# A change to a kernel

A Trainium2 kernel in raw Bass. Each change is traced through the code before it is run; then its result is given, and at the end why.

## The inputs

From the reference program:

~~~python
D_MODEL = 2048
BATCH = 1
SEQ = 256
DEPTH = 2
N_A = DEPTH // 2
N_B = DEPTH - N_A
POOL_WINDOWS = (2, 4, 8, 16)
N_POOL_GROUPS = len(POOL_WINDOWS)
POOL_GROUP = D_MODEL // N_POOL_GROUPS
N_HEADS = 16
QK_NOPE_DIM = 128
QK_ROPE_DIM = 64
QK_DIM = QK_NOPE_DIM + QK_ROPE_DIM
V_DIM = 128
Q_LORA_RANK = 512
KV_LORA_RANK = 512
ROPE_BASE = 10000.0
ATTN_SCALE = 1.0 / math.sqrt(QK_DIM)
Q_BLOCK = 128
FFN_MULT = 256
D_FF = ((8 * D_MODEL + 3 * FFN_MULT - 1) // (3 * FFN_MULT)) * FFN_MULT
NORM_EPS = 1e-6
POS_OFFSET_MAX = 4096
kernel_name = "yoco_pool_mla_hybrid"
_drawn_inputs = setup_inputs
def setup_inputs(seed: int = 0) -> dict:
    key = jax.random.key(seed)
    ks = jax.random.split(key, 24)
    f32 = jnp.float32
    def dense(k, shape, fan_in):
        return jax.random.normal(k, shape, f32) * (fan_in ** -0.5)
    def gain(k, shape):
        return 1.0 + 0.05 * jax.random.normal(k, shape, f32)
    x = jax.random.normal(ks[0], (BATCH, SEQ, D_MODEL), f32)
    positions = (jax.random.randint(ks[1], (BATCH, 1), 0, POS_OFFSET_MAX, dtype=jnp.int32)
                 + jnp.arange(SEQ, dtype=jnp.int32)[None, :])
    return {
        "x": x,
        "positions": positions,
        "pool_norm": gain(ks[2], (N_A, D_MODEL)),
        "pool_w": dense(ks[3], (N_A, N_POOL_GROUPS, POOL_GROUP, POOL_GROUP), POOL_GROUP),
        "pool_scale": gain(ks[4], (N_A, D_MODEL)),
        "kv_in_norm": gain(ks[5], (D_MODEL,)),
        "w_kv_a": dense(ks[6], (D_MODEL, KV_LORA_RANK + QK_ROPE_DIM), D_MODEL),
        "kv_latent_norm": gain(ks[7], (KV_LORA_RANK,)),
        "w_kv_b": dense(ks[8], (KV_LORA_RANK, N_HEADS * (QK_NOPE_DIM + V_DIM)), KV_LORA_RANK),
        "attn_norm": gain(ks[9], (N_B, D_MODEL)),
        "w_q_a": dense(ks[10], (N_B, D_MODEL, Q_LORA_RANK), D_MODEL),
        "q_latent_norm": gain(ks[11], (N_B, Q_LORA_RANK)),
        "w_q_b": dense(ks[12], (N_B, Q_LORA_RANK, N_HEADS * QK_DIM), Q_LORA_RANK),
        "w_o": dense(ks[13], (N_B, N_HEADS * V_DIM, D_MODEL), N_HEADS * V_DIM),
        "ffn_norm": gain(ks[14], (DEPTH, D_MODEL)),
        "w_gate": dense(ks[15], (DEPTH, D_MODEL, D_FF), D_MODEL),
        "w_up": dense(ks[16], (DEPTH, D_MODEL, D_FF), D_MODEL),
        "w_down": dense(ks[17], (DEPTH, D_FF, D_MODEL), D_FF),
        "final_norm": gain(ks[18], (D_MODEL,)),
    }
def setup_inputs(seed=0):
    import zlib
    import numpy as np
    out = dict(_drawn_inputs(seed))
    spreads = {}
    factors = {'kv_in_norm': 5.579, 'kv_latent_norm': 5.946, 'attn_norm': 8.0, 'q_latent_norm': 8.0}
    for name, (base, spread) in spreads.items():
        noise = np.random.default_rng([zlib.crc32(name.encode()), seed]).standard_normal(out[name].shape)
        drawn = base * np.exp(spread * noise) if base else spread * noise
        out[name] = __import__('jax').numpy.asarray(drawn.astype(out[name].dtype))
    for name, factor in factors.items():
        out[name] = (out[name] * factor).astype(out[name].dtype)
    return out
~~~

## The kernel

This version passes the check below. Parts that the changes do not touch are left out, as marked.

~~~python
from contextlib import ExitStack
import numpy as np
import concourse.bass as bass
from concourse import mybir
F32 = mybir.dt.float32
F32R = mybir.dt.float32r
I32 = mybir.dt.int32
ALU = mybir.AluOpType
ACT = mybir.ActivationFunctionType
P = 128
SEQ = 256
D_MODEL = 2048
# ... lines 13 to 15 left out
NOPE, ROPE, V_DIM = 128, 64, 128
# ... lines 17 to 19 left out
DT = D_MODEL // P
# ... lines 21 to 23 left out
GT = DT // GROUPS
# ... lines 25 to 27 left out
WEIGHT_SLOTS = 8
SPLIT_SLOTS = 4
TILES = 8
DTILES = FH // 2
COLS = 4 * P
LAST = D_MODEL // COLS
# ... lines 34 to 40 stand in the diff
C_FREQ = C_MASK + 2 * P
C_SIGN = C_FREQ + 1
C_COLS = C_SIGN + 1
SPILL = P + PAD
BAND_IN = SPILL + P
B_FIRST, B_SECOND, B_LOW, B_COLS = 0, SEQ, SEQ + P, SEQ + P + PAD
G_POOL, G_SCALE, G_KV, G_ATTN, G_FFN0, G_FFN1, G_FINAL, G_LKV, G_LQ, G_COLS = (
    0, DT, 2 * DT, 3 * DT, 4 * DT, 5 * DT, 6 * DT, 7 * DT, 7 * DT + LT, 7 * DT + 2 * LT)
def chunk_plan():
    chunks, tiles, c, t = {}, {}, 0, 0
    for name, nc_, nt in (
# ... lines 52 to 55 left out
        ("up2", 4 * FH, 2 * FH), ("down2", 2 * DT, DT), ("up3", 4 * FH, 2 * FH), ("down3", 2 * LAST_DT, LAST_DT), ("last", LAST_CHUNKS, 2),
# ... lines 57 to 59 left out
    chunks["end"] = c
    return chunks, tiles
CHUNK, TILE = chunk_plan()
# ... lines 63 to 65 left out
def chunk_elems(n):
    for ph in ("down0", "down1", "down2", "down3"):
        if CHUNK[ph] <= n < CHUNK[ph] + 2 * (LAST_DT if ph == "down3" else DT):
# ... lines 69 to 76 left out
def trunk(nc, xT, positions, consts, bands, gains, pool_w, w_kv_a, w_k_pe, w_q_a, w_kv_k, w_kv_v, w_q_nope, w_q_pe,
          w_o, w_gate, w_up, w_down, w_last, final_gain, out):
    with ExitStack() as ctx:
        def sem(name):
            return ctx.enter_context(nc.semaphore(name))
# ... lines 82 to 85 left out
        w_hi = sb("w_hi", [P, SPLIT_SLOTS, DTILES * P], F32R)
        w_lo = sb("w_lo", [P, SPLIT_SLOTS, DTILES * P], F32R)
        const = sb("const", [P, C_COLS])
        gain = sb("gain", [P, G_COLS, 1])
        ones = sb("ones", [P, P])
        eps = sb("eps", [P, 1])
# ... lines 92 to 101 left out
        KB = 1024
        region_at = nc.sbuf_base
        sb("region", [P, 80 * KB // 4])
        scratch_at = nc.sbuf_base
        sb("scratch", [P, (9 * KB + 64) // 4])
        def at(name, shape, dt, offset):
            return nc.alloc_sbuf_tensor_at(name, shape, dt, offset=offset)
        xg = at("xg", [P, DT, 2 * SEQ], F32R, region_at)
        act = at("act", [P, FH, 2 * SEQ], F32R, region_at + 32 * KB)
        pool_at = region_at + 32 * KB
        x_square = at("x_square", [P, DT, SEQ], F32, pool_at)
        z = at("z", [P, 2, 2, 2, GT * P], F32R, pool_at)
        x_pool = at("x_pool", [P, DT, SEQ], F32, pool_at + 16 * KB)
        band_in = at("band_in", [P, GROUPS, BAND_IN], F32, pool_at + 32 * KB)
        band = at("band", [P, GROUPS, B_COLS], F32R, pool_at + 38 * KB)
        tok_root = at("tok_root", [P, 2, 1], F32, scratch_at)
        tok_rstd = at("tok_rstd", [P, 2, 1], F32, scratch_at + 64)
        xk = at("xk", [P, DT, 2 * SEQ], F32R, region_at + 32 * KB)
        latent = at("latent", [P, 2, LT, 2 * SEQ], F32R, region_at + 64 * KB)
        lat_raw = at("lat_raw", [P, LT, SEQ], F32, scratch_at)
        lat_rstd = at("lat_rstd", [P, SEQ], F32, scratch_at + 6 * KB)
        lat_square = at("lat_square", [P, 2, SEQ], F32, scratch_at + 4 * KB)
        key_raw = at("key_raw", [P, SEQ], F32, scratch_at + 7 * KB)
        k_buf = at("k_buf", [P, 2, 2, 2 * SEQ], F32R, region_at)
        q_buf = at("q_buf", [P, 2, 2, 2 * SEQ], F32R, region_at + 8 * KB)
        v_buf = at("v_buf", [P, 2, 2, 2, 2 * V_DIM], F32R, region_at + 16 * KB)
        qpe_buf = at("qpe_buf", [P, 2, 2, SEQ], F32R, region_at + 24 * KB)
        kpe = at("kpe", [P, 3, SEQ], F32R, region_at + 28 * KB)
        heads = at("heads", [P, HG, 2, 2 * SEQ], F32R, region_at + 32 * KB)
        prob = at("prob", [P, 2, 3 * P], F32, scratch_at)
        probT = at("probT", [P, 2, 2, 3 * P], F32R, scratch_at + 3 * KB)
# ... lines 133 to 139 stand in the diff
        def square_of(t):
            return (cross, sums)[t % 4 // 2][:, t % 2, :]
        def product_bank(g, s):
# ... lines 143 to 148 stand in the diff
        SCORES, HEADS_OUT, STATS = 4, 6, 7
        x_landed = [sem(f"x_landed{q}") for q in range(4)]
        x_part = [sem(f"x_part{q}") for q in range(2)]
        w_part = [sem(f"w_part{q}") for q in range(2)]
        const_landed = sem("const_landed")
        gain_landed = sem("gain_landed")
# ... lines 155 to 157 left out
        chunks_used = sem("chunks_used")
        evacuated = sem("evacuated")
# ... lines 160 to 204 left out
        probT_hi = sem("probT_hi")
        probT_split = sem("probT_split")
        head_ready = sem("head_ready")
        head_hi = sem("head_hi")
        head_split = sem("head_split")
        turned = sem("turned")
# ... lines 211 to 216 stand in the diff
        y_gained = sem("y_gained")
        y_done_v = sem("y_done_v")
        y_done_a = sem("y_done_a")
        stored = sem("stored")
        v_step = sem("v_step")
        p_step = sem("p_step")
# ... lines 223 to 225 left out
        UPS = ("up0", "up1", "up2", "up3")
        DOWNS = ("down0", "down1", "down2", "down3")
        @block.sync
        def _(sp):
            def load(n, src, i=None):
                before = n - WEIGHT_SLOTS
                if before >= CHUNK["up0"]:
                    sp.wait_ge(lo_ready, plus(made(before), i, BODY))
                elif before >= 0:
                    sp.wait_ge(chunks_used, before + 1)
                sp.dma_start(raw[:, n % WEIGHT_SLOTS, 0:chunk_elems(n)], src).then_inc(landed[n % WEIGHT_SLOTS], 16)
            def load_x(first, last, done):
                sp.dma_start(x[:, first:last, :], xT[:, first:last, :]).then_inc(done, 16)
            def load_part(c, j, done):
                cols = slice(j * GT * P, (j + 1) * GT * P)
                sp.dma_start(raw[:, c, cols], pool_w[c][:, cols]).then_inc(done, 16)
            def load_bands(k, groups):
                sp.dma_start(band_in[:, groups, :], bands[:, groups, :]).then_inc(band_landed[k], 16)
            sp.dma_start(gain[:, :, :], gains).then_inc(gain_landed, 16)
# ... lines 245 to 256 left out
            load_bands(0, slice(0, 1))
            load(4, pool_w[4])
            load_bands(1, slice(1, GROUPS))
            for c in range(5, 2 * GROUPS):
                load(c, pool_w[c])
            sp.dma_start(const[:, :], consts).then_inc(const_landed, 16)
            sp.dma_start(pos_i[:, :], positions.partition_broadcast(P)).then_inc(pos_landed, 16)
            def ffn(layer, half):
                up, down = UPS[2 * layer + half], DOWNS[2 * layer + half]
                def up_body(b, i=None):
                    for c in range(BODY * b, BODY * (b + 1)):
                        of_up, part = c % 4 // 2, c % 2
                        if half == 0 and c < 4:
                            of_up, part = part, of_up
                        w = w_up if of_up else w_gate
                        row = ((layer * 2 + half) * FH + c // 4) * 2 + part
                        load(CHUNK[up] + c, w[plus(row, i, 4)], i)
                peel = 1 - half
                for b in range(peel):
                    up_body(b)
                with sp.Fori(0, FH // 2 - peel) as i:
                    up_body(peel, i)
                tiles = LAST_DT if (layer, half) == (1, 1) else DT
                with sp.Fori(0, tiles // 4) as i:
                    for c in range(BODY):
                        load(CHUNK[down] + c, w_down[plus((layer * 2 + half) * DT * 2 + c, i, BODY)], i)
# ... lines 283 to 288 left out
            for c in range(2):
                n = CHUNK["kpe"] + c
                sp.wait_ge(lo_ready, made(n - WEIGHT_SLOTS))
                sp.dma_start(raw[:, n % WEIGHT_SLOTS, 0:TILES * ROPE], w_k_pe[c]).then_inc(
                    landed[n % WEIGHT_SLOTS], 16)
            with sp.Fori(0, HG // 2) as i:
# ... lines 295 to 297 left out
            with sp.Fori(0, DT // 4) as i:
                for c in range(BODY):
                    load(CHUNK["wo"] + c, w_o[plus(2 * (c % 4) + c // 4, i, BODY)], i)
            ffn(1, 0)
            ffn(1, 1)
# ... lines 303 to 313 stand in the diff
                s = n % SPLIT_SLOTS
                pe.matmul(ps[:, bank, :], w_hi[:, s, j * P:(j + 1) * P], moving, start=start, stop=False)
                return pe.matmul(ps[:, bank, 0:SEQ], w_lo[:, s, j * P:(j + 1) * P], moving[:, 0:SEQ],
                                 start=False, stop=stop)
            def product_one(n, j, bank, moving, start, stop):
                s = n % SPLIT_SLOTS
                dst = ps[:, bank, 0:SEQ]
                pe.matmul(dst, w_hi[:, s, j * P:(j + 1) * P], moving[:, 0:SEQ], start=start, stop=False)
                pe.matmul(dst, w_hi[:, s, j * P:(j + 1) * P], moving[:, SEQ:], start=False, stop=False)
                return pe.matmul(dst, w_lo[:, s, j * P:(j + 1) * P], moving[:, 0:SEQ], start=False, stop=stop)
            def bank_free(t, i=None, per=0):
                if t >= 4:
                    pe.wait_ge(evacuated, plus(t - 3, i, per))
            def long_tile(n, t, operand, kts, i=None, per=0, each=None, product=product3):
                for c in range(2):
# ... lines 329 to 336 left out
                    mm.then_inc(chunks_used, 1)
            def first_tiles(n, t, xg_before, chunks=range(4)):
                for c in chunks:
                    half, m = c // 2, c % 2
                    pe.wait_ge(lo_ready, made(n + c))
                    if half == 0:
                        if t == TILE["up0"]:
                            pe.wait_ge(evacuated, GT + m + 1)
                        else:
                            bank_free(t + m)
                    for j in range(TILES):
                        kt = half * TILES + j
# ... lines 349 to 351 left out
                    mm.then_inc(chunks_used, 1)
# ... lines 353 to 360 left out
            def pool_product(g, half):
                c = 2 * g + half
                for j in range(2):
                    kt = 2 * half + j
# ... lines 365 to 371 left out
                mm.then_inc(chunks_used, 1)
# ... lines 373 to 378 left out
            def mix(g):
                pe.wait_ge(z_ready, 2 * g + 2)
                for j in range(GT):
                    t = GT * g + j
                    if t >= 4 and t not in (12, 13):
                        pe.wait_ge(evacuated, t - 3)
                    bank = mix_bank(t)
# ... lines 386 to 409 left out
            def ffn(layer, half, xg_before, stats):
                p = 2 * layer + half
                n0, t0 = CHUNK[UPS[p]], TILE[UPS[p]]
# ... lines 413 to 427 left out
                n0, t0 = CHUNK[DOWNS[p]], TILE[DOWNS[p]]
                if p == 3:
                    return
                long_tile(n0, t0, act, DTILES, each=lambda kt: pe.wait_ge(act_ready, p * FH + kt + 1))
# ... lines 432 to 457 left out
            def key_part(g, i=None):
# ... lines 459 to 464 left out
                mm.then_inc(chunks_used, 1)
            def value_part(g, i=None):
# ... lines 467 to 469 left out
                for m in range(2):
                    bank_free(t + m, i, 16)
                    dst = ps[:, (t + m) % 4, 0:2 * V_DIM]
                    for kt in range(LT):
                        wh = w_hi[:, s, kt * 2 * V_DIM:(kt + 1) * 2 * V_DIM]
                        wl = w_lo[:, s, kt * 2 * V_DIM:(kt + 1) * 2 * V_DIM]
# ... lines 476 to 480 left out
                mm.then_inc(chunks_used, 1)
            def query_rope_part(g, i=None):
# ... lines 483 to 487 left out
                mm.then_inc(chunks_used, 1)
            def query_part(g, i=None):
# ... lines 490 to 495 left out
                mm.then_inc(chunks_used, 1)
            def scores(g, hh, i=None):
                b = g % 2
                if hh == 0:
                    pe.wait_ge(evacuated, plus(TILE["heads"] + 8 * g + 6, i, 16))
# ... lines 501 to 505 left out
                bank = ps[:, SCORES + hh, :]
                first, k_both = slice(0, P), k_buf[:, b, hh, :].rearrange("p (o t) -> p o t", o=2)
# ... lines 508 to 511 left out
                dst, cols = bank[:, P:3 * P], slice(P, SEQ)
# ... lines 513 to 517 left out
                both = qpe_buf[:, b, hh, cols]
# ... lines 519 to 527 left out
            def head_output(g, hh, i=None):
                b = g % 2
                if hh == 0:
                    pe.wait_ge(evacuated, plus(TILE["heads"] + 8 * g + 8, i, 16))
# ... lines 532 to 534 left out
                for kt in range(2):
                    v_hi = v_buf[:, b, kt, 0, hh * V_DIM:(hh + 1) * V_DIM]
                    v_lo = v_buf[:, b, kt, 1, hh * V_DIM:(hh + 1) * V_DIM]
                    cols = slice(0, 2 * P) if kt == 0 else slice(2 * P, 3 * P)
                    dst = ps[:, HEADS_OUT + hh, kt * P:SEQ]
# ... lines 540 to 543 left out
            def wo_part(c, i=None, each=None):
                n, t = CHUNK["wo"] + c, TILE["wo"] + 4 * (c // BODY) + c % 4
                half = c // 4 % 2
                pe.wait_ge(lo_ready, plus(made(n), i, BODY))
                if half == 0:
                    bank_free(t, i, 4)
                for j in range(TILES):
                    kt = half * TILES + j
# ... lines 552 to 554 left out
                mm.then_inc(chunks_used, 1)
# ... lines 556 to 596 left out
            ffn(1, 1, None, None)
            def turn(q, bank):
                for s in range(2):
                    for j in range(COLS // P):
                        mm = pe.transpose(ps[:, bank + s, j * P:(j + 1) * P],
                                          x[:, q * COLS // P + j, s * P:(s + 1) * P], const[:, C_IDENT:C_IDENT + P])
# ... lines 603 to 622 stand in the diff
                          each=(lambda kt: pe.wait_ge(act_ready, 3 * FH + kt + 1)) if d == 0 else None)
                if d in (4, 8):
# ... lines 625 to 637 stand in the diff
            for c in range(both, LAST_CHUNKS):
# ... lines 639 to 646 stand in the diff
                if n >= CHUNK["end"]:
                    return
                e = chunk_elems(n)
                src = raw[:, n % WEIGHT_SLOTS, 0:e]
                if CHUNK["kpe"] <= n < CHUNK["kpe"] + 2:
                    src = raw[:, n % WEIGHT_SLOTS, 0:TILES * ROPE].rearrange("p (k o c) -> p k o c", k=TILES, o=1)
                    src = src.broadcast_to([P, TILES, 2, ROPE])
                sc.wait_ge(landed[n % WEIGHT_SLOTS], plus(16 * (n // WEIGHT_SLOTS + 1), i, 16))
                if n >= CHUNK["up0"] + SPLIT_SLOTS:
                    sc.wait_ge(chunks_used, plus(n - SPLIT_SLOTS + 1, i, BODY))
                dst = w_hi[:, n % SPLIT_SLOTS, 0:e]
                if CHUNK["kpe"] <= n < CHUNK["kpe"] + 2:
                    dst = dst.rearrange("p (k o c) -> p k o c", k=TILES, o=2)
                nc.scalar.activation(dst, src, ACT.Copy).then_inc(hi_ready, 1)
            def root_of(k, features):
# ... lines 662 to 664 left out
                nc.scalar.activation(root[:, :], ps[:, STATS, 0:SEQ], ACT.Sqrt, bias=eps[:, :],
                                     scale=1.0 / features).then_inc(root_ready, 1)
            def gained(t, tile_count, col, dst, i=None, per=0):
                sc.wait_ge(evacuated, plus(tile_count, i, per))
                nc.scalar.activation(dst[:, plus(t, i, per), 0:SEQ], x[:, plus(t, i, per), :], ACT.Identity,
                                     scale=gain[:, plus(col + t, i, per), :]).then_inc(xg_hi, 1)
            sc.wait_ge(init_ready, INIT)
            nc.scalar.activation(stat[:, 0, 7:8], eps[:, :], ACT.Sqrt)
# ... lines 673 to 677 left out
            def quarter_square(q):
                sc.wait_ge(x_landed[q], 16)
                nc.scalar.activation(x_square[:, 4 * q:4 * q + 4, :], x[:, 4 * q:4 * q + 4, :],
                                     ACT.Square).then_inc(squares_ready, 1)
            def product_hi(g):
                sc.wait_ge(chunks_used, 2 * g + 2)
# ... lines 684 to 688 left out
            def group_gained(g):
                for t in range(GT * g, GT * g + GT):
                    gained(t, TILE["pool"] + t + 1, G_FFN0, xg)
            def group_squares(g):
                for t in range(GT * g, GT * g + GT):
                    if t >= 4:
                        sc.wait_ge(squares_added, t - 3)
                    nc.scalar.activation(square_of(t), x[:, t, :], ACT.Square).then_inc(square_made, 1)
# ... lines 697 to 706 left out
            nc.scalar.activation(tok_root[:, :, :], ps[:, 0:2, 0:1], ACT.Sqrt, bias=eps[:, :],
                                 scale=1.0 / D_MODEL).then_inc(root_ready, 1)
# ... lines 709 to 717 left out
            def ffn_tile(p, f, splits, i=None):
                n, t = CHUNK[UPS[p]] + 4 * f, TILE[UPS[p]] + 2 * f
                bank = t % 4
                sc.wait_ge(chunks_used, plus(n + 4, i, BODY))
                nc.scalar.activation(cross[:, :, :], ps[:, bank:bank + 2, SEQ:], ACT.Copy).then_inc(cross_ready, 1)
# ... lines 723 to 768 left out
            def lat_pair(name, m):
                n, t = CHUNK[name] + 2 * m, TILE[name] + m
                sc.wait_ge(chunks_used, n + 4)
                sc.wait_ge(evacuated, t)
                nc.scalar.activation(cross[:, :, :], ps[:, t % 4:t % 4 + 2, SEQ:], ACT.Copy).then_inc(cross_ready, 1)
            def lat_split(which, number, col):
                for t in range(LT):
                    if t % 2 == 0:
                        sc.wait_ge(lat_scaled, 2 * number + t // 2 + 1)
                    nc.scalar.activation(latent[:, which, t, 0:SEQ], lat_raw[:, t, :], ACT.Identity,
                                         scale=gain[:, col + t, :]).then_inc(lat_hi, 1)
# ... lines 780 to 804 left out
            def swap_halves(dst, src, done):
                for q in range(4):
                    nc.scalar.activation(dst[32 * q:32 * q + 32, :], src[32 * (q ^ 1):32 * (q ^ 1) + 32, :],
                                         ACT.Copy).then_inc(done, 1)
# ... lines 809 to 812 left out
            def pair_hi(g, part, dst, i):
                n, t = CHUNK["heads"] + 4 * g + part, TILE["heads"] + 8 * g + 2 * part
                sc.wait_ge(chunks_used, plus(n + 1, i, BODY))
                nc.scalar.activation(dst[:, g % 2, :, 0:SEQ], ps[:, t % 4:t % 4 + 2, 0:SEQ],
                                     ACT.Copy).then_inc(pair_hi_ready, 1)
            def value_hi(g, i):
                n, t = CHUNK["heads"] + 4 * g + 3, TILE["heads"] + 8 * g + 6
                sc.wait_ge(chunks_used, plus(n + 1, i, BODY))
                nc.scalar.activation(v_buf[:, g % 2, :, 0, :], ps[:, t % 4:t % 4 + 2, 0:2 * V_DIM],
                                     ACT.Copy).then_inc(value_hi_ready, 1)
            def rope_swap(g, i):
                n, t = CHUNK["heads"] + 4 * g, TILE["heads"] + 8 * g
                sc.wait_ge(chunks_used, plus(n + 1, i, BODY))
# ... lines 826 to 840 left out
            def exps(g, hh, i):
                sc.wait_ge(max_ready, plus(4 * g + 2 * hh + 1, i, 8))
                nc.scalar.activation(prob[:, hh, P:], prob[:, hh, P:], ACT.Exp, bias=stat[:, hh, 3:4],
                                     accum_out=stat[:, hh, 5:6]).then_inc(exp_ready, 1)
                sc.wait_ge(max_ready, plus(4 * g + 2 * hh + 2, i, 8))
                nc.scalar.activation(prob[:, hh, 0:P], prob[:, hh, 0:P], ACT.Exp, bias=stat[:, hh, 2:3],
                                     accum_out=stat[:, hh, 4:5]).then_inc(exp_ready, 1)
            def slot(g, i=None):
# ... lines 849 to 855 left out
                if g == 0:
                    pair_hi(0, 1, q_buf, None)
                    sc.wait_ge(evacuated, TILE["kpe"] + 2)
# ... lines 859 to 880 left out
            nc.scalar.activation(key_raw[:, 0:1], eps[:, :], ACT.Exp)
# ... lines 882 to 887 left out
            n1, t1 = CHUNK["wo"], TILE["wo"]
# ... lines 889 to 902 left out
            for c in range(4, BODY):
                wo(c)
            with sc.Fori(0, DT // 4 - 1) as i:
                for c in range(BODY, 2 * BODY):
                    wo(c, i)
# ... lines 908 to 917 stand in the diff
                    last_square(q, s)
            n1 = CHUNK["down3"]
            for c in range(2 * LAST_DT + LAST_CHUNKS):
                split(n1 + c + SPLIT_SLOTS)
                if c in (9, 17):
                    turned_squares(c // 8 - 1)
                if c == 2 * LAST_DT + 1:
                    turned_squares(LAST - 2)
# ... lines 926 to 942 stand in the diff
        @block.vector
        def _(ve):
            steps = [0, None, 0]
            def begun(ins):
                steps[0] += 1
# ... lines 948 to 961 left out
            def split(n, i=None):
                if n >= CHUNK["end"]:
                    return
                e = chunk_elems(n)
                src, hi, lo = raw[:, n % WEIGHT_SLOTS, 0:e], w_hi[:, n % SPLIT_SLOTS, 0:e], w_lo[:, n % SPLIT_SLOTS, 0:e]
                if CHUNK["kpe"] <= n < CHUNK["kpe"] + 2:
                    src = raw[:, n % WEIGHT_SLOTS, 0:TILES * ROPE].rearrange("p (k o c) -> p k o c", k=TILES, o=1)
                    src = src.broadcast_to([P, TILES, 2, ROPE])
                    hi = hi.rearrange("p (k o c) -> p k o c", k=TILES, o=2)
                    lo = lo.rearrange("p (k o c) -> p k o c", k=TILES, o=2)
                ve.wait_ge(hi_ready, plus(made(n), i, BODY))
                nc.vector.tensor_tensor(lo, src, hi.bitcast(F32), ALU.subtract).then_inc(lo_ready, 1)
# ... lines 974 to 977 left out
            def gained(t, col, dst, number, i=None, per=0):
                ve.wait_ge(xg_hi, plus(number, i, per))
                nc.vector.scalar_tensor_tensor(
                    dst[:, plus(t, i, per), SEQ:], x[:, plus(t, i, per), :], gain[:, plus(col + t, i, per), :],
                    dst[:, plus(t, i, per), 0:SEQ].bitcast(F32), ALU.mult, ALU.subtract).then_inc(xg_ready, 1)
            def rope_angles():
                step(nc.vector.tensor_copy(turns[:, :], pos_i[:, :]))
                step(nc.vector.tensor_scalar(angle[:, :], turns[:, :], const[:, C_FREQ:C_FREQ + 1], None, ALU.mult))
                magic = 1.5 * 2.0 ** 23
                step(nc.vector.tensor_scalar(turns[:, :], angle[:, :], 1.0 / (2.0 * np.pi), None, ALU.mult))
                step(nc.vector.tensor_scalar(turns[:, :], turns[:, :], magic, None, ALU.add))
                step(nc.vector.tensor_scalar(turns[:, :], turns[:, :], -magic, None, ALU.add))
                rest = 2.0 * np.pi
                for part in range(5):
                    e = np.floor(np.log2(rest)) - 7
                    c = float(np.floor(rest / 2.0 ** e) * 2.0 ** e) if part < 4 else float(np.float32(rest))
                    rest -= c
                    step(nc.vector.scalar_tensor_tensor(angle[:, :], turns[:, :], -c, angle[:, :], ALU.mult, ALU.add))
                pi_low = 3.1415925
                step(nc.vector.tensor_scalar(angle[:, :], angle[:, :], pi_low, -pi_low, ALU.min, ALU.max))
                step(nc.vector.scalar_tensor_tensor(turns[:, :], angle[:, :], -1.0, angle[:, :], ALU.mult, ALU.max))
                nc.vector.tensor_scalar(turns[:, :], turns[:, :], -1.0, float(np.pi / 2), ALU.mult,
                                        ALU.add).then_inc(angle_ready, 1)
# ... lines 1001 to 1014 left out
            def product_lo(g):
                for s in range(2):
                    ve.wait_ge(z_hi, 2 * g + s + 1)
                    nc.vector.scalar_tensor_tensor(
                        z[:, g % 2, s, 1, :], ps[:, product_bank(g, s), :], tok_rstd[:, s, :],
                        z[:, g % 2, s, 0, :].bitcast(F32), ALU.mult, ALU.subtract).then_inc(z_ready, 1)
            def pool_out(t):
                ve.wait_ge(mixed, t + 1)
                nc.vector.scalar_tensor_tensor(x[:, t, :], ps[:, mix_bank(t), 0:SEQ], gain[:, G_SCALE + t, :],
                                               x[:, t, :], ALU.mult, ALU.add).then_inc(evacuated, 1)
# ... lines 1025 to 1034 left out
            def ffn_tile(p, f, splits, i=None):
                t = TILE[UPS[p]] + 2 * f
                bank = t % 4
                ve.wait_ge(cross_ready, plus(crossed[0] + f + 1, i, 2))
                nc.vector.tensor_tensor(sums[:, :, :], ps[:, bank:bank + 2, 0:SEQ], cross[:, :, :],
                                        ALU.add).then_inc(evacuated, 2)
                ve.wait_ge(evacuated, plus(t + 2, i, 4))
                r = rstd[:, :].rearrange("p (o t) -> p o t", o=1).broadcast_to([P, 2, SEQ])
                nc.vector.tensor_tensor(sums[:, :, :], sums[:, :, :], r, ALU.mult).then_inc(sums_ready, 1)
                splits[0]()
                ve.wait_ge(gate_ready, plus(p * FH + f + 1, i, 2))
                nc.vector.tensor_tensor(product[:, :], gate_act[:, :], sums[:, 1, :], ALU.mult).then_inc(product_ready, 1)
# ... lines 1047 to 1052 left out
            def into_x(t, d, used, i=None, per=0):
                b = t % 4
                xd = x[:, plus(d, i, per), :]
                ve.wait_ge(chunks_used, plus(used, i, BODY))
                step(nc.vector.tensor_tensor(xd, ps[:, b, 0:SEQ], xd, ALU.add))
                nc.vector.tensor_tensor(xd, ps[:, b, SEQ:], xd, ALU.add).then_inc(evacuated, 1)
# ... lines 1059 to 1098 left out
            def lat_add(name, m):
# ... lines 1100 to 1104 left out
                nc.vector.tensor_tensor(sums[:, :, :], ps[:, t % 4:t % 4 + 2, 0:SEQ], cross[:, :, :],
                                        ALU.add).then_inc(evacuated, 2)
                ve.wait_ge(evacuated, t + 2)
            def lat_scale(m):
                r = rstd[:, :].rearrange("p (o t) -> p o t", o=1).broadcast_to([P, 2, SEQ])
                nc.vector.tensor_tensor(lat_raw[:, m:m + 2, :], sums[:, :, :], r, ALU.mult).then_inc(lat_sum, 1)
# ... lines 1111 to 1114 left out
            def lat_norm(which, number, col, beside=(lambda: None, lambda: None)):
                r = lat_rstd[:, :].rearrange("p (o t) -> p o t", o=1).broadcast_to([P, 2, SEQ])
                for m in (0, 2):
                    nc.vector.tensor_tensor(lat_raw[:, m:m + 2, :], lat_raw[:, m:m + 2, :], r,
                                            ALU.mult).then_inc(lat_scaled, 1)
                    beside[m // 2]()
                for t in range(LT):
                    ve.wait_ge(lat_hi, number * LT + t + 1)
                    nc.vector.scalar_tensor_tensor(
                        latent[:, which, t, SEQ:], lat_raw[:, t, :], gain[:, col + t, :],
                        latent[:, which, t, 0:SEQ].bitcast(F32), ALU.mult, ALU.subtract).then_inc(lat_ready, 1)
# ... lines 1126 to 1157 left out
            nc.vector.tensor_tensor(lat_square[:, 0, :], lat_square[:, 0, :], lat_square[:, 1, :],
                                    ALU.add).then_inc(pair_squared, 1)
            split(n0 + 15 + SPLIT_SLOTS)
            lat_rstd_of(1)
            def key_scale():
                ve.wait_ge(chunks_used, CHUNK["kpe"] + 2)
                nc.vector.tensor_tensor(key_raw[:, :], ps[:, TILE["kpe"] % 4, 0:SEQ], rstd[:, :],
                                        ALU.mult).then_inc(evacuated, 2)
# ... lines 1166 to 1171 left out
            def pair_lo(g, part, dst, i):
                t = TILE["heads"] + 8 * g + 2 * part
                ve.wait_ge(pair_hi_ready, plus(2 * g + part, i, 4))
                nc.vector.tensor_tensor(dst[:, g % 2, :, SEQ:], ps[:, t % 4:t % 4 + 2, 0:SEQ],
                                        dst[:, g % 2, :, 0:SEQ].bitcast(F32), ALU.subtract).then_inc(evacuated, 2)
            def value_lo(g, i):
                t = TILE["heads"] + 8 * g + 6
                ve.wait_ge(value_hi_ready, plus(g + 1, i, 2))
                nc.vector.tensor_tensor(v_buf[:, g % 2, :, 1, :], ps[:, t % 4:t % 4 + 2, 0:2 * V_DIM],
                                        v_buf[:, g % 2, :, 0, :].bitcast(F32), ALU.subtract).then_inc(evacuated, 2)
            def rope_cos(g, i):
                t = TILE["heads"] + 8 * g
# ... lines 1184 to 1186 left out
                nc.vector.tensor_tensor(gate_act[:, :], ps[:, t % 4, 0:SEQ], cos[:, :], ALU.mult).then_inc(evacuated, 2)
            def rope_lo(g, i):
                ve.wait_ge(query_rope_hi, plus(g + 1, i, 2))
                a, b = slice(0, 64), slice(64, P)
# ... lines 1191 to 1203 left out
            def row_max(g, hh, i):
                ve.wait_ge(scores_ready, plus(2 * g + hh + 1, i, 4))
                scored, first, second = ps[:, SCORES + hh, :], prob[:, hh, 0:P], prob[:, hh, P:]
                begun(nc.vector.tensor_tensor(first, scored[:, 3 * P:], const[:, C_MASK + P:C_MASK + 2 * P], ALU.add))
                begun(nc.vector.tensor_tensor_reduce(second, scored[:, P:3 * P], const[:, C_MASK:C_MASK + 2 * P],
                                                     ATTN_SCALE, -3.0e38, ALU.add, ALU.max, stat[:, hh, 1:2]))
                settled()
                nc.vector.tensor_scalar(stat[:, hh, 3:4], stat[:, hh, 1:2], -1.0, None, ALU.mult).then_inc(max_ready, 1)
                step(nc.vector.tensor_tensor_reduce(first, scored[:, 0:P], first, ATTN_SCALE, -3.0e38, ALU.add,
                                                    ALU.max, stat[:, hh, 0:1]))
                nc.vector.tensor_scalar(stat[:, hh, 2:3], stat[:, hh, 0:1], -1.0, None, ALU.mult).then_inc(max_ready, 1)
            def normalise(g, hh, i):
                ve.wait_ge(exp_ready, plus(4 * g + 2 * hh + 2, i, 8))
                step(nc.vector.reciprocal(stat[:, hh, 6:8], stat[:, hh, 4:6]))
                nc.vector.tensor_scalar(prob[:, hh, 0:P], prob[:, hh, 0:P], stat[:, hh, 6:7], None,
                                        ALU.mult).then_inc(prob_ready, 1)
                nc.vector.tensor_scalar(prob[:, hh, P:], prob[:, hh, P:], stat[:, hh, 7:8], None,
                                        ALU.mult).then_inc(prob_ready, 1)
            lat_norm(KV, 1, G_LKV, beside=(key_scale, lambda: None))
            def slot(g, i=None):
# ... lines 1224 to 1229 left out
                    split(n + SPLIT_SLOTS)
                    pair_lo(0, 2, k_buf, None)
                    rope_lo(0, None)
                    key_lo()
                    split(n + 1 + SPLIT_SLOTS)
                else:
# ... lines 1236 to 1247 stand in the diff
                    probT_lo_half(g - 1, i)
                split(n + 2 + SPLIT_SLOTS, i)
                value_lo(g, i)
                split(n + 3 + SPLIT_SLOTS, i)
            slot(0)
            slot(1)
# ... lines 1254 to 1256 left out
            n1, t1 = CHUNK["wo"], TILE["wo"]
            heads_lo_half(HG - 2, None)
            split(n1 + SPLIT_SLOTS)
            row_max(HG - 1, 0, None)
            row_max(HG - 1, 1, None)
# ... lines 1262 to 1272 left out
                split(n1 + c + SPLIT_SLOTS, i)
                if c // 4 % 2:
                    gained(d, G_FFN1, xg, 3 * DT + d + 1, i, 4)
            for c in range(4, BODY):
                wo(c)
            loop(DT // 4 - 1, 4, lambda i: [wo(c, i) for c in range(BODY, 2 * BODY)])
            ffn(1, 0, 6, None)
            ffn(1, 1, None, None)
            def last_gain(q, s):
                ve.wait_ge(last_squared, 2 * q + s + 1)
                cols = slice(q * COLS, (q + 1) * COLS)
                nc.vector.tensor_tensor(y[:, s, cols], ps[:, last_bank(q, s), :], gain_row[:, cols],
                                        ALU.mult).then_inc(y_gained, 1)
            n1, t1 = CHUNK["down3"], TILE["down3"]
            ve.wait_ge(row_landed, 16)
            for c in range(2 * LAST_DT + LAST_CHUNKS):
                if c % 2 == 1 and c < 2 * LAST_DT:
                    into_x(t1 + c // 2, c // 2, n1 + c + 1)
                split(n1 + c + SPLIT_SLOTS)
                if c in (9, 17):
                    last_gain(c // 8 - 1, 0)
                    last_gain(c // 8 - 1, 1)
# ... lines 1295 to 1313 stand in the diff
        @block.gpsimd
        def _(gp):
            steps = [0, None, 0]
            def step(ins):
                steps[0] += 1
                ins.then_inc(p_step, 1)
                gp.wait_ge(p_step, plus(steps[0], steps[1], steps[2]))
            for ap, value in ((ones[:, :], 1.0), (eps[:, :], EPS), (band[:, :, :].bitcast(F32), 0.0),
# ... lines 1322 to 1324 left out
            for k, groups in enumerate((slice(0, 1), slice(1, GROUPS))):
# ... lines 1326 to 1334 left out
            def add_square(k, src, d, i=None):
                step(nc.gpsimd.tensor_tensor(square[:, :], src, src, ALU.mult))
                nc.gpsimd.tensor_tensor(square_sum[:, :], square_sum[:, :], square[:, :],
                                        ALU.add).then_inc(squares_added, 1)
# ... lines 1339 to 1342 left out
            def stream_squares(k, phase):
                start_sum(k)
                def tile(d, i=None):
                    gp.wait_ge(evacuated, plus(TILE[phase] + d + 1, i, 4))
# ... lines 1347 to 1360 left out
            def split(n):
                gp.wait_ge(hi_ready, made(n))
                e, s = chunk_elems(n), n % SPLIT_SLOTS
                nc.gpsimd.tensor_tensor(w_lo[:, s, 0:e], raw[:, n % WEIGHT_SLOTS, 0:e], w_hi[:, s, 0:e].bitcast(F32),
                                        ALU.subtract).then_inc(lo_ready, 1)
            start_sum(1)
            for t in range(DT):
                gp.wait_ge(square_made, t + 1)
                nc.gpsimd.tensor_tensor(square_sum[:, :], square_sum[:, :], square_of(t),
                                        ALU.add).then_inc(squares_added, 1)
# ... lines 1371 to 1373 left out
            gp.wait_ge(chunks_used, CHUNK["kva"])
# ... lines 1375 to 1379 left out
            gp.wait_ge(evacuated, TILE["heads"] + 2)
            step(nc.gpsimd.tensor_tensor(cross[:, 0, :], cross[:, 0, :], sin[:, :], ALU.mult))
            nc.gpsimd.tensor_tensor(gate_act[:, :], gate_act[:, :], cross[:, 0, :], ALU.add).then_inc(rope_done, 1)
# ... lines 1383 to 1385 left out
            nc.gpsimd.tensor_tensor(key_raw[:, :], key_raw[:, :], product[:, :], ALU.add).then_inc(key_turned, 1)
            def rotate(g, i=None):
                gp.wait_ge(evacuated, plus(TILE["heads"] + 8 * g + 2, i, 16))
                step(nc.gpsimd.tensor_tensor(cross[:, g % 2, :], cross[:, g % 2, :], sin[:, :], ALU.mult))
                nc.gpsimd.tensor_tensor(gate_act[:, :], gate_act[:, :], cross[:, g % 2, :],
                                        ALU.add).then_inc(rope_done, 1)
# ... lines 1392 to 1399 left out
def shape_constants():
    c = np.zeros((P, C_COLS), np.float32)
    c[:, C_IDENT:C_IDENT + P] = np.eye(P)
    row, col = np.arange(P)[:, None], np.arange(P)[None, :]
    c[:, C_MASK + P:C_MASK + 2 * P] = np.where(col <= row, 0.0, -1.0e30)
    half = ROPE // 2
# ... lines 1406 to 1463 left out
~~~

## The check

Each version is built for the chip and then run in the instruction-level simulator with its race detector on. The run must end, and the outputs must be finite and agree with the reference within bounds. A version can fail by a data race, a semaphore race, a deadlock, NaN or inf, wrong values, a read of memory that it has not written, or a refusal by the build. The simulator fills memory that was never written with NaN and refuses most reads of bytes that still belong to an earlier tile.

## Change 1, to the kernel above

~~~diff
--- before.py
+++ after.py
@@ -34,7 +34,8 @@
 LAST_DT = DT - COLS // P
 KPC = 2
 LAST_CHUNKS = FH // KPC
-Y_CUTS = (0, D_MODEL * 5 // 16, D_MODEL * 5 // 8, D_MODEL * 13 // 16, D_MODEL)
+Y_CUTS = (0, D_MODEL // 8, D_MODEL * 3 // 8, D_MODEL * 5 // 8, D_MODEL * 13 // 16, D_MODEL)
+V_PIECES, A_PIECES = (0, 1, 2), (3, 4)
 BODY = WEIGHT_SLOTS
 C_IDENT = 0
 C_MASK = C_IDENT + P
@@ -133,7 +134,7 @@
         stat = at("stat", [P, 2, 8], F32, scratch_at + 9 * KB)
         y = at("y", [P, 2, D_MODEL], F32, region_at)
         gain_row = at("gain_row", [P, D_MODEL], F32, region_at + 16 * KB)
-        last_stat = at("last_stat", [P, 2, LAST + 4], F32, region_at + 24 * KB)
+        last_stat = at("last_stat", [P, 2, LAST + 5], F32, region_at + 24 * KB)
         pos_i = at("pos_i", [P, SEQ], I32, scratch_at + 4 * KB + KB // 2)
         angle = at("angle", [P, SEQ], F32, scratch_at)
         turns = at("turns", [P, SEQ], F32, scratch_at + KB)
@@ -143,6 +144,8 @@
             return (4, 6, 2, 6)[g] + s
         def mix_bank(t):
             return ((0, 1, 4, 5), (0, 1, 4, 5), (2, 3, 4, 5), (6, 7, 4, 5))[t // GT][t % GT]
+        END_CUTS = (0, COLS // 2, COLS)
+        END_BANKS = (7, TILE["down3"] % 4)
         def last_bank(q, s):
             return 4 + 2 * (q % 2) + s
         ps = ctx.enter_context(nc.psum_tensor("ps", [P, 8, 512], F32))
@@ -211,6 +214,7 @@
         last_done = sem("last_done")
         row_landed = sem("row_landed")
         last_squared = sem("last_squared")
+        last_half = sem("last_half")
         last_sum = sem("last_sum")
         last_root = sem("last_root")
         last_rstd = sem("last_rstd")
@@ -303,11 +307,12 @@
             for c in range(LAST_CHUNKS):
                 load(CHUNK["last"] + c, w_last[c])
             for half in range(2):
-                for done, k in ((y_done_v, 0), (y_done_a, 2), (y_done_v, 1), (y_done_a, 3)):
-                    sp.wait_ge(done, 2 * half + k % 2 + 1)
+                for done, k in ((y_done_v, 0), (y_done_a, 3), (y_done_v, 1), (y_done_a, 4), (y_done_v, 2)):
+                    pieces = A_PIECES if k in A_PIECES else V_PIECES
+                    sp.wait_ge(done, len(pieces) * half + pieces.index(k) + 1)
                     cols = slice(Y_CUTS[k], Y_CUTS[k + 1])
                     sp.dma_start(out[half, :, cols], y[:, half, cols]).then_inc(stored, 16)
-            sp.wait_ge(stored, 2 * 4 * 16)
+            sp.wait_ge(stored, 2 * len(V_PIECES + A_PIECES) * 16)
         @block.tensor
         def _(pe):
             def product3(n, j, bank, moving, start, stop):
@@ -603,20 +608,26 @@
                     mm.then_inc(turned, 1)
             def residual(s):
                 for j in range(COLS // P):
-                    pe.matmul(ps[:, last_bank(LAST - 1, s), j * P:(j + 1) * P], x[:, LAST_DT + j, s * P:(s + 1) * P],
-                              const[:, C_IDENT:C_IDENT + P], start=(j == 0), stop=False, is_transpose=True)
-            def last_part(c, s):
+                    bank = last_bank(LAST - 1, 0) if s == 0 else END_BANKS[j * P // END_CUTS[1]]
+                    pe.matmul(ps[:, bank, j * P:(j + 1) * P], x[:, LAST_DT + j, s * P:(s + 1) * P],
+                              const[:, C_IDENT:C_IDENT + P], start=(j * P in ((0,) if s == 0 else END_CUTS)), stop=False,
+                              is_transpose=True)
+            def last_part(c, s, first=0, end=COLS):
                 n = CHUNK["last"] + c
                 w = n % SPLIT_SLOTS
-                dst = ps[:, last_bank(LAST - 1, s), :]
+                bank = last_bank(LAST - 1, 0) if s == 0 else END_BANKS[first // END_CUTS[1]]
+                dst = ps[:, bank, first:end]
                 for j in range(KPC):
                     kt = KPC * c + j
                     hi, lo = (act[:, kt, part * SEQ + s * P:part * SEQ + (s + 1) * P] for part in range(2))
-                    wh, wl = w_hi[:, w, j * COLS:(j + 1) * COLS], w_lo[:, w, j * COLS:(j + 1) * COLS]
+                    wh, wl = (part[:, w, j * COLS + first:j * COLS + end] for part in (w_hi, w_lo))
                     pe.matmul(dst, hi, wh, start=False, stop=False)
                     pe.matmul(dst, hi, wl, start=False, stop=False)
                     mm = pe.matmul(dst, lo, wh, start=False, stop=(kt == FH - 1))
                 return mm
+            def end_part(c):
+                last_part(c, 1, END_CUTS[0], END_CUTS[1])
+                return last_part(c, 1, END_CUTS[1], END_CUTS[2])
             n0, t0 = CHUNK["down3"], TILE["down3"]
             for d in range(LAST_DT):
                 long_tile(n0 + 2 * d, t0 + d, act, DTILES,
@@ -625,13 +636,14 @@
                     pe.wait_ge(evacuated, t0 + d)
                     turn(d // 4 - 1, last_bank(d // 4 - 1, 0))
             pe.wait_ge(y_gained, 4)
+            pe.wait_ge(evacuated, t0 + LAST_DT - 3)
             for s in range(2):
                 residual(s)
             both = LAST_CHUNKS - SPLIT_SLOTS
             for c in range(both):
                 pe.wait_ge(lo_ready, made(CHUNK["last"] + c))
                 last_part(c, 0)
-                last_part(c, 1).then_inc(chunks_used, 1)
+                end_part(c).then_inc(chunks_used, 1)
                 if c == 0:
                     pe.wait_ge(evacuated, t0 + LAST_DT)
                     turn(LAST - 2, last_bank(LAST - 2, 0))
@@ -639,8 +651,10 @@
                 pe.wait_ge(lo_ready, made(CHUNK["last"] + c))
                 mm = last_part(c, 0)
             mm.then_inc(last_done, 1)
-            for c in range(both, LAST_CHUNKS):
-                last_part(c, 1).then_inc(chunks_used, 1)
+            for c in range(both, LAST_CHUNKS - 1):
+                end_part(c).then_inc(chunks_used, 1)
+            last_part(LAST_CHUNKS - 1, 1, END_CUTS[0], END_CUTS[1]).then_inc(last_half, 1)
+            last_part(LAST_CHUNKS - 1, 1, END_CUTS[1], END_CUTS[2]).then_inc(chunks_used, 1)
         @block.scalar
         def _(sc):
             def split(n, i=None):
@@ -908,10 +922,15 @@
             ffn(1, 0, 6)
             ffn(1, 1, None)
             nc.scalar.dma_start(gain_row[:, :], final_gain.partition_broadcast(P)).then_inc(row_landed, 16)
-            nc.scalar.activation(last_stat[:, 0, LAST + 3:], eps[:, :], ACT.Sqrt)
+            nc.scalar.activation(last_stat[:, 0, LAST + 4:], eps[:, :], ACT.Sqrt)
             def last_square(q, s):
                 nc.scalar.activation(y[:, s, q * COLS:(q + 1) * COLS], ps[:, last_bank(q, s), :], ACT.Square,
                                      accum_out=last_stat[:, s, q:q + 1]).then_inc(last_squared, 1)
+            def end_square(h, col):
+                first, end = END_CUTS[h:h + 2]
+                nc.scalar.activation(y[:, 1, (LAST - 1) * COLS + first:(LAST - 1) * COLS + end],
+                                     ps[:, END_BANKS[h], first:end], ACT.Square,
+                                     accum_out=last_stat[:, 1, col:col + 1]).then_inc(last_squared, 1)
             def turned_squares(q):
                 for s in range(2):
                     sc.wait_ge(turned, 2 * q + s + 1)
@@ -926,17 +945,20 @@
             for s in range(2):
                 if s == 0:
                     sc.wait_ge(last_done, 1)
+                    last_square(LAST - 1, 0)
                 else:
+                    sc.wait_ge(last_half, 1)
+                    end_square(0, 0)
                     sc.wait_ge(chunks_used, CHUNK["end"])
-                last_square(LAST - 1, s)
-                sc.wait_ge(last_squared, 2 * LAST - 1 + s)
-                sc.wait_ge(last_sum, s + 1)
+                    end_square(1, LAST - 1)
+                sc.wait_ge(last_squared, 2 * LAST - 1 + 2 * s)
+                sc.wait_ge(last_sum, 1 + 2 * s)
                 nc.scalar.activation(last_stat[:, s, LAST:LAST + 1], last_stat[:, s, LAST - 1:LAST], ACT.Sqrt,
-                                     bias=last_stat[:, s, LAST + 2:LAST + 3],
+                                     bias=last_stat[:, s, LAST + 2 + s:LAST + 3 + s],
                                      scale=1.0 / D_MODEL).then_inc(last_root, 1)
                 sc.wait_ge(last_rstd, s + 1)
-                sc.wait_ge(y_gained, 2 * LAST - 1 + s)
-                for k in (2, 3):
+                sc.wait_ge(y_gained, 2 * LAST - 1 + 2 * s)
+                for k in A_PIECES:
                     cols = slice(Y_CUTS[k], Y_CUTS[k + 1])
                     nc.scalar.activation(y[:, s, cols], y[:, s, cols], ACT.Copy,
                                          scale=last_stat[:, s, LAST + 1:LAST + 2]).then_inc(y_done_a, 1)
@@ -1236,12 +1258,12 @@
                     if g >= 2:
                         heads_lo_half(g - 2, i)
                     row_max(g - 1, 0, i)
+                    row_max(g - 1, 1, i)
                     rope_cos(g, i)
-                    row_max(g - 1, 1, i)
                     normalise(g - 1, 0, i)
                     normalise(g - 1, 1, i)
+                    split(n + SPLIT_SLOTS, i)
                     pair_lo(g, 1, q_buf, i)
-                    split(n + SPLIT_SLOTS, i)
                     split(n + 1 + SPLIT_SLOTS, i)
                     rope_lo(g, i)
                     pair_lo(g, 2, k_buf, i)
@@ -1295,19 +1317,34 @@
                 if c == 2 * LAST_DT + 1:
                     last_gain(LAST - 2, 0)
                     last_gain(LAST - 2, 1)
+            ve.wait_ge(last_squared, 2 * (LAST - 1))
             for s in range(2):
                 step(nc.vector.tensor_tensor(last_stat[:, s, 0:1], last_stat[:, s, 0:1], last_stat[:, s, 1:2], ALU.add))
                 step(nc.vector.tensor_tensor(last_stat[:, s, 0:1], last_stat[:, s, 0:1], last_stat[:, s, 2:3], ALU.add))
                 nc.vector.tensor_scalar(last_stat[:, s, LAST + 2:LAST + 3], last_stat[:, s, 0:1], 1.0 / D_MODEL, EPS,
                                         ALU.mult, ALU.add).then_inc(last_sum, 1)
+            def end_gain(h):
+                first, end = END_CUTS[h:h + 2]
+                cols = slice((LAST - 1) * COLS + first, (LAST - 1) * COLS + end)
+                ve.wait_ge(last_squared, 2 * LAST + h)
+                nc.vector.tensor_tensor(y[:, 1, cols], ps[:, END_BANKS[h], first:end], gain_row[:, cols],
+                                        ALU.mult).then_inc(y_gained, 1)
             for s in range(2):
-                last_gain(LAST - 1, s)
+                if s == 0:
+                    last_gain(LAST - 1, 0)
+                else:
+                    ve.wait_ge(last_squared, 2 * LAST)
+                    nc.vector.scalar_tensor_tensor(
+                        last_stat[:, 1, LAST + 3:LAST + 4], last_stat[:, 1, 0:1], 1.0 / D_MODEL,
+                        last_stat[:, 1, LAST + 2:LAST + 3], ALU.mult, ALU.add).then_inc(last_sum, 1)
+                    end_gain(0)
+                    end_gain(1)
                 ve.wait_ge(last_root, s + 1)
                 nc.vector.reciprocal(last_stat[:, s, LAST + 1:LAST + 2],
                                      last_stat[:, s, LAST:LAST + 1]).then_inc(last_rstd, 1)
                 ve.wait_ge(last_rstd, s + 1)
-                ve.wait_ge(y_gained, 2 * LAST - 1 + s)
-                for k in (0, 1):
+                ve.wait_ge(y_gained, 2 * LAST - 1 + 2 * s)
+                for k in V_PIECES:
                     cols = slice(Y_CUTS[k], Y_CUTS[k + 1])
                     nc.vector.tensor_scalar(y[:, s, cols], y[:, s, cols], last_stat[:, s, LAST + 1:LAST + 2], None,
                                             ALU.mult).then_inc(y_done_v, 1)
~~~

### Trace

1. Hunks in order.
- `Y_CUTS` gets six entries; `V_PIECES`, `A_PIECES` are new names.
- `last_stat` grows by one column per half.
- `END_CUTS=(0,256,512)` and `END_BANKS=(7, TILE["down3"] % 4)` are new.
- Semaphore `last_half` is new.
- The sync store loop has five pieces per half.
- PE: `residual`, `last_part`, `end_part`, a new wait on `evacuated`, and the tail of the chunk loop.
- Scalar: the warm-up column, `end_square`, and the final loop.
- Vector `slot`: `row_max(g-1,1)` before `rope_cos`, and one `split` before `pair_lo`.
- Vector tail: a wait, `end_gain`, a `scalar_tensor_tensor`, new counts.

2. Constants. LAST = 2048/512 = 4. D_FF = 5632, which is 44 tiles, so FH = 22. KPC = 2 gives LAST_CHUNKS = 11, LAST_DT = 12, `both` = 7. `last_bank(3,0)` = 6, `last_bank(3,1)` = 7, and q=2 uses banks 4 and 5.

3. Does the second half of s=1 land in a free bank? Bank `t0 % 4` holds down3 tiles d=0, 4, 8. The new `pe.wait_ge(evacuated, t0 + LAST_DT - 3)` is t0+9. Under the convention of `bank_free` (tile t waits for t-3, so tile t-4 is out), t0+9 means tile d=8 is out. Tiles 9, 10, 11 lie in the three other low banks. In `into_x` the first read is followed by `step`, and the second carries the increment, so both reads are over. Bank 7 was last used by `turn(1, 6)`, whose gains are covered by `y_gained` 4. Both banks are free.

4. Could that wait hang? All twelve `long_tile` calls are issued earlier on PE. Vector reaches `into_x` for d=8 at c=17, just before the `last_gain(1, ...)` calls that give `y_gained` 4. Nothing in that stretch needs `residual`, so no cycle.

5. Accumulation bits. For s=1, `start=(j*P in END_CUTS)` is true at j=0 (bank 7) and j=2 (bank t0%4). `j*P // 256` gives 0,0,1,1. The Trainium skill's PSUM page states that a first matmul clears the bits of its whole 2 KiB bank and that a later one without the flag overwrites where the bit is clear. So j=1 and j=3 overwrite in their own banks, and an fp32 transpose sets the bits. The matmuls with `start=False` then add to columns 0:256 of bank 7 and 256:512 of bank t0%4, exactly the written columns. For s=0, only j=0 starts, in bank 6. Old sums in bank t0%4 are not added in.

6. Weight slices: `j*COLS+first : j*COLS+end` reach at most 1024 of the 1408 columns in a slot, and destination and moving are both 256 wide. `stop` comes at kt=21 in each bank.

7. Chunk counts. c=0..6 increment `chunks_used` through `end_part`; c=7..9 likewise; c=10 gives `last_half` on the first part and `chunks_used` on the second. That is 11 in all, so `CHUNK["end"]` is reached. The four slots of chunks 7..10 stay loaded, since `split` returns at `CHUNK["end"]`.

8. PSUM meetings at the tail. `end_square(0, 0)` waits for `last_half` and reads bank 7 while PE may still write bank t0%4: different banks. The increment sits on the last matmul into bank 7, and matmuls complete in order. `end_gain(0)` reads bank 7 after `last_squared` 8, while scalar may read bank t0%4. `end_gain(1)` waits for 9. No two engines share a bank.

9. Semaphore totals.
- `last_squared`: six from q=0..2, then 7, 8, 9. Waits: 6, 7 (`last_gain`), 8, 8, 9 on vector; 7 and 9 on scalar.
- `y_gained`: 6, then 7, 8, 9; waits 7 and 9.
- `last_sum`: 1, 2 from the sums, 3 from `scalar_tensor_tensor`; waits 1 and 3.
Each is incremented by one engine in its program order, so no wait can be met by the wrong increment.

10. Columns of `last_stat`, nine per half: 0..3 squares, 4 root, 5 reciprocal, 6 bias, 7 new bias, 8 warm-up. The warm-up `LAST + 4:` is one column, so it no longer falls on column 7. Scalar's bias is `LAST+2+s`: 6 for s=0, 7 for s=1. Column 7 of s=1 is written before `last_sum` 3, which scalar awaits.

11. Arithmetic for s=1: column 6 = (q0+q1+q2)/D + EPS. Column 0 is replaced by the first half's sum; column 7 = column0/D + column 6. The root adds column 3 (second half)/D. The total is the full mean plus EPS. The replacement needs `accum_out` to overwrite; the printed `exps` reuses `stat[:, hh, 4:6]` every trip and relies on the same.

12. Is scalar's overwrite of `last_stat[:, 1, 0:1]` ordered after vector's read of it in the s=1 `tensor_scalar`? Scalar has awaited only `last_sum` 1 by then. But before `end_square(0, 0)` it passes `last_rstd` 1 and `y_gained` 7, incremented by vector instructions issued after that `tensor_scalar`. The skill's PSUM page calls the vector queue strict FIFO; thus the read is over.

13. Vector's own read of column 6 after writing it: a same-engine read after write needs a wait. Between stand `ve.wait_ge(last_rstd, 1)` on the later reciprocal and the wait for `last_squared` 8. The column-0 read is covered by the latter. The operands are fp32 SBUF in the same partitions, legal for the engine.

14. Deadlock in the tail: scalar issues both `end_square` calls without waiting on s=1 vector work; vector makes the third `last_sum` after 8; scalar roots after 9 and 3; vector takes the reciprocal at `last_root` 2. The chain runs forward.

15. Stores. Pieces are 0:256, 256:768, 768:1280, 1280:1664, 1664:2048, covering everything. Vector waits: 3*half+1..3, total 6; scalar: 2*half+1..2, total 4. The final wait is 160 = ten stores of 16. Scalar's pieces begin at 1280, inside q=2, but `y_gained` 7 or 9 covers all gains of that half.

16. `slot` reorder. `rope_cos(g)` gives `evacuated` for tiles t, t+1, still ahead of `pair_lo(g,1)`, so that count's order is kept; splits keep their order too. Could `row_max(g-1,1)` now wait on something behind `rope_cos(g)`? It needs `scores(g-1,1)`, which waits for `evacuated` of slot g-1, already given. A hang would need PE to place `key_part(g)`, which reuses those banks, before `scores(g-1,1)`; PE's slot order is left out.

17. The moved `split` waits for scalar's copy of chunk n+4, which needs `chunks_used` n+1, the rope part. Neither that nor `pair_hi(g,1)` needs `pair_lo(g,1)`. Something on scalar needing it earlier, such as `value_hi(g)`, would have to stand before that copy; scalar's order is left out. `row_max` and `rope_cos` share no written buffer in the printed lines.

18. Weighing. No printed line yields a fault. The riskiest new access is the reuse of column 0 of `last_stat` for s=1, closed by `sc.wait_ge(last_rstd, s + 1)` of the s=0 trip; next is the borrowed low bank, closed by the t0+9 wait. The residue is a hang from the `slot` reorder through unseen lines. The forecast is a pass.

Verdict before the run: it passes the check (chance of passing: 84 in 100).

### Result

The version passed the check. It also gave the right result on a Trainium2 chip.

## Why change 1 passed

A near version failed with a data race:

~~~text
PsumBankConflict: PSUM bank conflict (core 0): Activation READ(ps) and the earlier DVE READ(ps) both use PSUM bank 6, partitions 0-31, and nothing orders them: the earlier instruction is DVE instruction #1449 and engine Activation is only synchronized with DVE instructions through #1442.
Prior Instruction I-9349 : DVE TensorTensor wait:S[last_done]>=1 out=[dt.float32@y_73_set+1536:[[4096, 128], [1, 512]]] in=[dt.float32@ps_set+3072:[[4096, 128], [1, 512]], dt.float32@gain_row_74_set+1536:[[2048, 128], [1, 512]]] op=AluOpType.mult  update:S[y_gained]++1
[cut]
~~~

From that version to this one (the hunks that bear on the fault; 4 others are left out):

~~~diff
--- before.py
+++ after.py
@@ -136,5 +136,4 @@
         gain_row = at("gain_row", [P, D_MODEL], F32, region_at + 16 * KB)
         last_stat = at("last_stat", [P, 2, LAST + 5], F32, region_at + 24 * KB)
-        unused = at("unused", [P, 2 * COLS], F32, region_at + 26 * KB)
         pos_i = at("pos_i", [P, SEQ], I32, scratch_at + 4 * KB + KB // 2)
         angle = at("angle", [P, SEQ], F32, scratch_at)
@@ -146,4 +145,6 @@
         def mix_bank(t):
             return ((0, 1, 4, 5), (0, 1, 4, 5), (2, 3, 4, 5), (6, 7, 4, 5))[t // GT][t % GT]
+        END_CUTS = (0, COLS // 2, COLS)
+        END_BANKS = (7, TILE["down3"] % 4)
         def last_bank(q, s):
             return 4 + 2 * (q % 2) + s
@@ -630,4 +637,5 @@
                     turn(d // 4 - 1, last_bank(d // 4 - 1, 0))
             pe.wait_ge(y_gained, 4)
+            pe.wait_ge(evacuated, t0 + LAST_DT - 3)
             for s in range(2):
                 residual(s)
@@ -919,8 +927,9 @@
                 nc.scalar.activation(y[:, s, q * COLS:(q + 1) * COLS], ps[:, last_bank(q, s), :], ACT.Square,
                                      accum_out=last_stat[:, s, q:q + 1]).then_inc(last_squared, 1)
-            def end_square(s, first, end, col):
-                nc.scalar.activation(unused[:, s * COLS + first:s * COLS + end],
-                                     ps[:, last_bank(LAST - 1, s), first:end], ACT.Square,
-                                     accum_out=last_stat[:, s, col:col + 1]).then_inc(last_squared, 1)
+            def end_square(h, col):
+                first, end = END_CUTS[h:h + 2]
+                nc.scalar.activation(y[:, 1, (LAST - 1) * COLS + first:(LAST - 1) * COLS + end],
+                                     ps[:, END_BANKS[h], first:end], ACT.Square,
+                                     accum_out=last_stat[:, 1, col:col + 1]).then_inc(last_squared, 1)
             def turned_squares(q):
                 for s in range(2):
@@ -937,17 +946,17 @@
                 if s == 0:
                     sc.wait_ge(last_done, 1)
-                    end_square(0, 0, COLS, LAST - 1)
+                    last_square(LAST - 1, 0)
                 else:
                     sc.wait_ge(last_half, 1)
-                    end_square(1, 0, COLS // 2, 0)
+                    end_square(0, 0)
                     sc.wait_ge(chunks_used, CHUNK["end"])
-                    end_square(1, COLS // 2, COLS, LAST - 1)
+                    end_square(1, LAST - 1)
                 sc.wait_ge(last_squared, 2 * LAST - 1 + 2 * s)
-                sc.wait_ge(last_sum, 1 if s == 0 else 3)
+                sc.wait_ge(last_sum, 1 + 2 * s)
                 nc.scalar.activation(last_stat[:, s, LAST:LAST + 1], last_stat[:, s, LAST - 1:LAST], ACT.Sqrt,
                                      bias=last_stat[:, s, LAST + 2 + s:LAST + 3 + s],
                                      scale=1.0 / D_MODEL).then_inc(last_root, 1)
                 sc.wait_ge(last_rstd, s + 1)
-                sc.wait_ge(y_gained, 2 * LAST - 1 + s)
+                sc.wait_ge(y_gained, 2 * LAST - 1 + 2 * s)
                 for k in A_PIECES:
                     cols = slice(Y_CUTS[k], Y_CUTS[k + 1])
@@ -1293,10 +1302,5 @@
             ffn(1, 1, None, None)
             def last_gain(q, s):
-                if q < LAST - 1:
-                    ve.wait_ge(last_squared, 2 * q + s + 1)
-                elif s == 0:
-                    ve.wait_ge(last_done, 1)
-                else:
-                    ve.wait_ge(chunks_used, CHUNK["end"])
+                ve.wait_ge(last_squared, 2 * q + s + 1)
                 cols = slice(q * COLS, (q + 1) * COLS)
                 nc.vector.tensor_tensor(y[:, s, cols], ps[:, last_bank(q, s), :], gain_row[:, cols],
@@ -1320,16 +1324,25 @@
                 nc.vector.tensor_scalar(last_stat[:, s, LAST + 2:LAST + 3], last_stat[:, s, 0:1], 1.0 / D_MODEL, EPS,
                                         ALU.mult, ALU.add).then_inc(last_sum, 1)
+            def end_gain(h):
+                first, end = END_CUTS[h:h + 2]
+                cols = slice((LAST - 1) * COLS + first, (LAST - 1) * COLS + end)
+                ve.wait_ge(last_squared, 2 * LAST + h)
+                nc.vector.tensor_tensor(y[:, 1, cols], ps[:, END_BANKS[h], first:end], gain_row[:, cols],
+                                        ALU.mult).then_inc(y_gained, 1)
             for s in range(2):
-                if s == 1:
+                if s == 0:
+                    last_gain(LAST - 1, 0)
+                else:
                     ve.wait_ge(last_squared, 2 * LAST)
                     nc.vector.scalar_tensor_tensor(
-                        last_stat[:, s, LAST + 3:LAST + 4], last_stat[:, s, 0:1], 1.0 / D_MODEL,
-                        last_stat[:, s, LAST + 2:LAST + 3], ALU.mult, ALU.add).then_inc(last_sum, 1)
-                last_gain(LAST - 1, s)
+                        last_stat[:, 1, LAST + 3:LAST + 4], last_stat[:, 1, 0:1], 1.0 / D_MODEL,
+                        last_stat[:, 1, LAST + 2:LAST + 3], ALU.mult, ALU.add).then_inc(last_sum, 1)
+                    end_gain(0)
+                    end_gain(1)
                 ve.wait_ge(last_root, s + 1)
                 nc.vector.reciprocal(last_stat[:, s, LAST + 1:LAST + 2],
                                      last_stat[:, s, LAST:LAST + 1]).then_inc(last_rstd, 1)
                 ve.wait_ge(last_rstd, s + 1)
-                ve.wait_ge(y_gained, 2 * LAST - 1 + s)
+                ve.wait_ge(y_gained, 2 * LAST - 1 + 2 * s)
                 for k in V_PIECES:
                     cols = slice(Y_CUTS[k], Y_CUTS[k + 1])
~~~

In the changed kernel, as before it, scalar and vector both read the same PSUM banks at the tail: each square is followed by a gain over the same columns. It holds because vector waits for the square. `last_gain` keeps `ve.wait_ge(last_squared, 2 * q + s + 1)`, which for q=3, s=0 is 7, the count after `last_square(LAST - 1, 0)`. `end_gain` has `ve.wait_ge(last_squared, 2 * LAST + h)`, 8 and 9, for the two halves.

The near version dropped that order: for q=3, s=0 it used `ve.wait_ge(last_done, 1)`, and scalar's `end_square(0, 0, COLS, LAST - 1)` waited on the same `last_done`. The message shows the vector instruction I-9349 with `S[last_done]>=1`, reading ps+3072, which is 6*512, bank 6. The id of the Activation read is cut, but of the printed scalar lines only that `end_square` reads bank 6 after `last_done`. The rule is stated by the message and by the Trainium skill's PSUM page: two engines on one bank and quadrant collide, read against read included. The near version's separate `unused` output removed the clash of writes to `y`, not the clash of reads in the bank.

The other half of the safety is that the second half of s=1 has its own bank in `END_BANKS`, freed by `pe.wait_ge(evacuated, t0 + LAST_DT - 3)`.

The trace in hindsight. The forecast was right. Step 9 decided it for bank 6, by its wait for 7 on `last_gain`; step 8 closed bank 7 and the low bank with 8 and 9 but did not treat scalar and vector on bank 6 by name. Steps 3 and 5 closed the borrowed bank and its accumulation bits. Steps 16 and 17 rested on left-out PE and scalar lines, and step 11 on the inference that `accum_out` overwrites. The pass settles the hang doubt of 16 and 17 in the simulator, and the correct results fit the overwrite; the chip run also gave the right result.

To carry over. When a change lets two engines read one matmul result at a kernel's tail, check that one engine's wait counts the other's completed read of that bank, not merely the producing matmul; separate output buffers do not remove a read-read bank conflict.
